# A change to a kernel

A Trainium2 kernel in raw Bass. Each change is traced through the code before it is run; then its result is given, and at the end why.

## The inputs

From the reference program:

~~~python
D_MODEL = 1024
BATCH = 1
SEQ = 2048
DEPTH = 2
GRID_W = 64
CTX_LEN = 256
HEAD_DIM = 64
N_Q_HEADS = 12
N_KV_HEADS = 4
Q_PER_KV = N_Q_HEADS // N_KV_HEADS
ATTN_W = N_Q_HEADS * HEAD_DIM
KV_W = N_KV_HEADS * HEAD_DIM
ROPE_THETA = 10000.0
ROPE_PAIRS = HEAD_DIM // 4
Q_BLOCK = 128
N_FGROUPS = 4
FGROUP_W = 64
FNET_W = N_FGROUPS * FGROUP_W
EVEN_MIX_W = ATTN_W + FNET_W
EVEN_IN_W = 2 * ATTN_W + 2 * KV_W + 2 * FNET_W
EVEN_SPLITS = [ATTN_W, 2 * ATTN_W, 2 * ATTN_W + KV_W, 2 * ATTN_W + 2 * KV_W, 2 * ATTN_W + 2 * KV_W + FNET_W]
MLSTM_HEADS = 4
MLSTM_HEAD_DIM = 256
MLSTM_W = MLSTM_HEADS * MLSTM_HEAD_DIM
CHUNK = 128
N_GATES = 4 * MLSTM_HEADS
ODD_IN_W = 5 * MLSTM_W + N_GATES
ODD_SPLITS = [MLSTM_W, 2 * MLSTM_W, 3 * MLSTM_W, 4 * MLSTM_W, 5 * MLSTM_W]
N_EVEN = (DEPTH + 1) // 2
N_ODD = DEPTH // 2
ALPHA = (2.0 * DEPTH) ** 0.25
BETA = (8.0 * DEPTH) ** -0.25
EPS = 1e-6
kernel_name = 'hybrid_gqa_fnet_mlstm_prefix_dit'
_drawn_inputs = setup_inputs
def setup_inputs(seed: int = 0) -> dict:
    key = jax.random.key(seed)
    ks = jax.random.split(key, 17)
    nrm = lambda k, shape, std: jax.random.normal(k, shape, jnp.float32) * std
    lin = jnp.linspace(3.0, 6.0, MLSTM_HEADS, dtype=jnp.float32)
    zer = jnp.zeros((MLSTM_HEADS,), jnp.float32)
    gate_base = jnp.concatenate([zer, lin, zer, lin])
    return {
        'x': nrm(ks[0], (BATCH, SEQ, D_MODEL), 1.0),
        'c': nrm(ks[1], (BATCH, D_MODEL), 1.0),
        'ctx': nrm(ks[2], (BATCH, CTX_LEN, D_MODEL), 1.0),
        'c_ctx': nrm(ks[3], (D_MODEL,), 1.0),
        'ada_w': nrm(ks[4], (DEPTH, D_MODEL, 3 * D_MODEL), 0.5 * D_MODEL ** -0.5),
        'ada_b': nrm(ks[5], (DEPTH, 3 * D_MODEL), 0.02),
        'post_ln_gain': 1.0 + nrm(ks[6], (DEPTH, D_MODEL), 0.02),
        'post_ln_bias': nrm(ks[7], (DEPTH, D_MODEL), 0.02),
        'even_w_in': nrm(ks[8], (N_EVEN, D_MODEL, EVEN_IN_W), D_MODEL ** -0.5),
        'even_q_gain': 1.0 + nrm(ks[9], (N_EVEN, HEAD_DIM), 0.02),
        'even_k_gain': 1.0 + nrm(ks[10], (N_EVEN, HEAD_DIM), 0.02),
        'even_f_gain': 1.0 + nrm(ks[11], (N_EVEN, N_FGROUPS, FGROUP_W), 0.02),
        'even_w_fmix': nrm(ks[12], (N_EVEN, N_FGROUPS, FGROUP_W, FGROUP_W), FGROUP_W ** -0.5),
        'even_w_out': nrm(ks[13], (N_EVEN, EVEN_MIX_W, D_MODEL), BETA * EVEN_MIX_W ** -0.5),
        'odd_w_in': nrm(ks[14], (N_ODD, D_MODEL, ODD_IN_W), D_MODEL ** -0.5),
        'odd_gate_bias': gate_base + nrm(ks[15], (N_ODD, N_GATES), 0.1),
        'odd_w_out': nrm(ks[16], (N_ODD, MLSTM_W, D_MODEL), BETA * MLSTM_W ** -0.5),
    }
def setup_inputs(seed=0):
    import zlib
    import numpy as np
    out = dict(_drawn_inputs(seed))
    spreads = {}
    factors = {'even_q_gain': 8.0, 'even_k_gain': 8.0, 'even_f_gain': 21.807}
    for name, (base, spread) in spreads.items():
        noise = np.random.default_rng([zlib.crc32(name.encode()), seed]).standard_normal(out[name].shape)
        drawn = base * np.exp(spread * noise) if base else spread * noise
        out[name] = __import__('jax').numpy.asarray(drawn.astype(out[name].dtype))
    for name, factor in factors.items():
        out[name] = (out[name] * factor).astype(out[name].dtype)
    return out
~~~

## The kernel

This version passes the check below. Parts that the changes do not touch are left out, as marked.

~~~python
from contextlib import ExitStack
import numpy as np
import concourse.bass as bass
from concourse import mybir
F32 = mybir.dt.float32
F32R = mybir.dt.float32r
ALU = mybir.AluOpType
ACT = mybir.ActivationFunctionType
AX = mybir.AxisListType
P = 128
D = 1024
KD = D // P
SEQ, CTX = 2048, 256
T = SEQ + CTX
NT = T // P
# ... lines 16 to 18 left out
HD = 64
NQ, NKV = 12, 4
QPK = NQ // NKV
QW, KVW, FW = NQ * HD, NKV * HD, 256
MH, MD = 4, 256
W0_COLS = 2560
W1_COLS = 5 * D
CH = 512
EPS = 1e-6
ALPHA = 4.0 ** 0.25
MASKED = 1e30
C_QK, C_V, C_U, C_GATE = 0, QW + KVW, QW + 2 * KVW, QW + 2 * KVW + FW
C1_K, C1_V, C1_Q, C1_O, C1_Z = (i * D for i in range(5))
# ... lines 32 to 38 stand in the diff
    def sb(self, name, shape, dt=F32):
        return self.stack.enter_context(self.nc.sbuf_tensor(name, shape, dt))
    def ps(self, name, shape=(P, 512)):
        return self.stack.enter_context(self.nc.psum_tensor(name, list(shape), F32))
    def sem(self, name, count=None):
        new = [self.nc.alloc_semaphore(name if count is None else f"{name}{i}") for i in range(count or 1)]
        self.sems += new
        return new[0] if count is None else new
# ... lines 47 to 58 left out
    def __init__(self, eng, sem, base=0):
        self.eng, self.sem, self.base, self.n = eng, sem, base, 0
# ... lines 61 to 65 left out
def modulation(nc, m, a, s, keep):
# ... lines 67 to 72 left out
    cols = m.sb("mod_cols", [P, 2, 16, 2])
# ... lines 74 to 93 left out
    with nc.Block() as block:
        @block.sync
        def _(sp):
            sp.dma_start(ct[:], a["c_cols"]).then_inc(small, 16)
            sp.dma_start(bcol[:], a["ada_b_cols"]).then_inc(small, 16)
            for l in range(2):
                sp.dma_start(brow[:, l, :], a["ada_b"][l:l + 1, 2 * D:3 * D].broadcast_to([P, D])).then_inc(small, 16)
            for n in range(2 * NCH):
                l, c = n // NCH, n % NCH
                if n >= 2:
                    sp.wait_ge(*used[n - 2])
                sp.dma_start(wbuf[:, n % 2], a["ada_w"][l, :, c * CH:(c + 1) * CH].rearrange("(k p) n -> p k n", p=P)).then_inc(w_ld[n % 2], 16)
        @block.scalar
        def _(act):
            act.wait_ge(small, 64)
            nc.scalar.activation(sil[:], ct[:], ACT.Silu).then_inc(silu_done, 1)
            for n, (l, src, h) in enumerate(rows):
                act.wait_ge(row_done, n + 1)
                act.dma_start(s["gates"][l * 2 + src, :, h * CH:(h + 1) * CH], gate[:, n, :]).then_inc(st, 16)
            act.wait_ge(st, 16 * len(rows))
        @block.vector
        def _(dve):
# ... lines 116 to 119 left out
            for l in range(2):
                dve.wait_ge(*used[l * NCH + 3])
                nc.vector.tensor_tensor(cols[:, l], pcol[:, 0:32].rearrange("p (t s) -> p t s", s=2),
                                        bcol[:, l, :].unsqueeze(2).broadcast_to([P, 16, 2]), ALU.add).then_inc(col_done, 1)
                dve.wait_ge(col_done, PER_LAYER * l + 1)
                nc.vector.tensor_scalar(cols[:, l, 8:16], cols[:, l, 8:16], 1.0, None, ALU.add).then_inc(col_done, 1)
                dve.wait_ge(col_done, PER_LAYER * l + 2)
                for which in range(2):
                    v = cols[:, l, 8 * which:8 * which + 8, :]
                    nc.vector.tensor_copy(keep["mod"][:, l, which, CT:NT, :], v[:, :, 0].unsqueeze(1).broadcast_to([P, LT, KD])).then_inc(col_done, 1)
                    nc.vector.tensor_copy(keep["mod"][:, l, which, 0:CT, :], v[:, :, 1].unsqueeze(1).broadcast_to([P, CT, KD])).then_inc(col_done, 1)
# ... lines 131 to 136 left out
        def _(pe):
            pe.wait_ge(rows_done, 2)
            nr = 0
            for n in range(2 * NCH):
                l, c = n // NCH, n % NCH
                pe.wait_ge(w_ld[n % 2], 16 * (n // 2 + 1))
                if c < 4:
                    if l == 1 and c == 0:
                        pe.wait_ge(col_done, 1)
                    for j in range(4):
                        t = 4 * c + j
                        for k in range(KD):
                            mm = nc.tensor.matmul(pcol[:, 2 * t:2 * t + 2], wbuf[:, n % 2, k, j * P:(j + 1) * P], sil[:, k, :],
                                                  start=(k == 0), stop=(k == KD - 1))
                    mm.then_inc(col_mm, 1)
                else:
                    for src in range(2 - l):
                        if nr >= 2:
                            pe.wait_ge(row_done, nr - 1)
                        for k in range(KD):
                            mm = nc.tensor.matmul(prow[nr % 2][:], sil_row[:, src, k, :], wbuf[:, n % 2, k, :], start=(k == 0), stop=(k == KD - 1))
                        mm.then_inc(row_mm, 1)
                        nr += 1
    m.end()
def normalised(nc, m, layer, x_src, mod, h_hi, h_lo, first, count, ident, w_src, wbuf):
# ... lines 162 to 179 left out
    with nc.Block() as block:
        @block.sync
        def _(sp):
            with sp.Fori(0, count // 2) as v:
                for p in range(2):
                    sp.wait_ge(x_used[p], v)
                    sp.dma_start(x[:, p, :], x_src[bass.ds((2 * v + p + first) * P, P), :]).then_inc(x_ld[p], 16)
        @block.vector
        def _(dve):
# ... lines 189 to 209 left out
            def body(n, p, v):
                statistics(n + 1, 1 - p, v + p)
                modulate(n, p, v)
                normalise(n + 1, 1 - p, v + p)
# ... lines 214 to 218 left out
            def weights_low(i):
                part = slice(i * PIECE, (i + 1) * PIECE)
# ... lines 221 to 250 left out
        def _(act):
# ... lines 252 to 255 left out
            def body(n, p, v):
                act.wait_ge(mcol_done, n + 1)
                act.wait_ge(tr_done[p], v + 1)
                act.wait_ge(lo_done[p], v)
                for k in range(KD // 2, KD):
                    ins = nc.scalar.activation(hf[:, p, k, :], tp[p][:, k // 4, (k % 4) * P:(k % 4 + 1) * P],
                                               ACT.Identity, bias=mcol[:, p, 0, k:k + 1], scale=mcol[:, p, 1, k:k + 1])
                ins.then_inc(hf2_done[p], 1)
                act.wait_ge(hf_done[p], v + 1)
                act.wait_ge(hf2_done[p], v + 1)
                nc.scalar.activation(h_hi[:, :, n, :], hf[:, p], ACT.Copy).then_inc(hi_done[p], 1)
# ... lines 267 to 270 left out
            for n in range(2 * HALF, count):
                body(n, n % 2, n // 2)
                if n % 2 == 0:
                    part = slice((n // 2 - HALF) * PIECE, (n // 2 - HALF + 1) * PIECE)
                    nc.scalar.activation(whi[:, 0, part], wst[:, part], ACT.Copy).then_inc(first_w_hi, 1)
        @block.tensor
        def _(pe):
            with pe.Fori(0, count // 2) as v:
                for p in range(2):
                    pe.wait_ge(x_used[p], v + 1)
                    pe.wait_ge(hf_done[p], v)
                    pe.wait_ge(hf2_done[p], v)
                    for k in range(KD):
                        tr = nc.tensor.transpose(tp[p][:, k // 4, (k % 4) * P:(k % 4 + 1) * P], xn[:, p, k * P:(k + 1) * P], ident[:])
                    tr.then_inc(tr_done[p], 1)
# ... lines 286 to 289 left out
def projected(nc, m, tag, w_src, out, h_hi, h_lo, wbuf, chunks, first, tiles, gates=None, ahead=0):
    wst, whi, wlo = wbuf
    nt = len(tiles)
    NS = nt // 2
    stage = m.sb(tag + "stage", [P, NS, CH])
    acc = [m.ps(tag + f"acc{i}") for i in range(NS)]
    w_ld, hi_done, lo_done = m.sem(tag + "w_ld"), m.sem(tag + "w_hi"), m.sem(tag + "w_lo")
    used = m.sem(tag + "w_used", 2)
    mm_done, out_done, stored = m.sem(tag + "mm", NS), m.sem(tag + "out", NS), m.sem(tag + "stored", NS)
# ... lines 299 to 318 left out
    with nc.Block() as block:
        @block.sync
        def _(sp):
            def store(c, v, p):
                for j in range(nt):
                    q = j % NS
                    sp.wait_ge(out_done[q], 2 * c + j // NS + 1)
                    sp.dma_start(out[(first + tiles[j]) * P:(first + tiles[j] + 1) * P, bass.ds((c + c0) * CH, CH)], stage[:, q, :]).then_inc(stored[q], 16)
            over_chunks(sp, store)
            for q in range(NS):
                sp.wait_ge(stored[q], 16 * 2 * nch)
        @block.scalar
        def _(act):
            if gates is not None:
                act.dma_start(wg[:], wg_src).then_inc(g_ld, 16)
                act.dma_start(gbias[:], gbias_src).then_inc(g_ld, 16)
            def load(c, v, p):
                act.wait_ge(lo_done, c - 1)
                act.dma_start(wst[:], w_src[:, bass.ds((c + c0) * CH, CH)].rearrange("(k p) n -> p k n", p=P)).then_inc(w_ld, 16)
                act.wait_ge(w_ld, 16 * c)
                act.wait_ge(used[p], v)
                nc.scalar.activation(whi[:, p], wst[:], ACT.Copy).then_inc(hi_done, 1)
            over_loads(act, load)
        @block.gpsimd
        def _(pool):
            def split(c, v, p):
                pool.wait_ge(w_ld, 16 * c)
                pool.wait_ge(hi_done, c)
                nc.gpsimd.tensor_tensor(wlo[:, p], wst[:], whi[:, p].bitcast(F32), ALU.subtract).then_inc(lo_done, 1)
            over_loads(pool, split)
        @block.vector
        def _(dve):
# ... lines 351 to 358 left out
            def out_of_psum(c, v, p):
                for j in range(nt):
# ... lines 361 to 366 left out
                    nc.vector.tensor_copy(stage[:, q, :], acc[q][:]).then_inc(out_done[q], 1)
            over_chunks(dve, out_of_psum)
        @block.tensor
        def _(pe):
            if gates is not None:
                pe.wait_ge(g_split, 2)
                for i, (t0, n) in enumerate(spans):
                    if i >= 2:
                        pe.wait_ge(g_out, i - 1)
                    for k in range(KD):
                        mm = split_mm(nc, gacc[i % 2][:, 0:n * P], wg_hi[:, k, :], wg_lo[:, k, :],
                                      h_hi[:, k, t0:t0 + n, :].rearrange("p t n -> p (t n)"), h_lo[:, k, t0:t0 + n, :].rearrange("p t n -> p (t n)"),
                                      k == 0, k == KD - 1)
                    mm.then_inc(g_mm, 1)
            def products(c, v, p):
                pe.wait_ge(lo_done, c)
                for j in range(nt):
                    q = j % NS
                    pe.wait_ge(out_done[q], 2 * c + j // NS)
                    for k in range(KD):
                        mm = split_mm(nc, acc[q][:], h_hi[:, k, tiles[j], :], h_lo[:, k, tiles[j], :], whi[:, p, k, :], wlo[:, p, k, :], k == 0, k == KD - 1)
                    mm.then_inc(mm_done[q] if j < nt - 1 else used[p], 1)
            over_chunks(pe, products)
def projections(nc, m, a, s, keep, layer, graw):
    ncols = (W0_COLS, W1_COLS)[layer]
    x_src, w_src, out = ((a["x"], a["w0"], s["proj0"]), (s["x1"], a["w1"], s["proj1"]))[layer]
    for part, (first, count) in enumerate(PARTS):
# ... lines 394 to 398 left out
        normalised(nc, m, layer, x_src, keep["mod"], h_hi, h_lo, first, count, keep["ident"], w_src, wbuf)
# ... lines 400 to 419 left out
def over_turns(eng, count, before, body, after=None):
# ... lines 421 to 435 left out
def heads(nc, m, a, s, keep, kres, vres):
# ... lines 437 to 445 left out
    gf = m.sb("hd_gf", [P, FW])
    half, eps = m.sb("hd_half", [P, C_GATE // HD]), m.sb("hd_eps", [P, C_GATE // HD])
    prod = m.sb("hd_prod", [P, 4, NHD, 32])
    rot = m.sb("hd_rot", [P, 2, NHD, HD])
    parts = m.sb("hd_parts", [P, NQ + 2 * NKV, P], F32R)
    qt = m.sb("hd_qt", [P, 2, NQ, P], F32R)
    NGR = (NQ + 2 * NKV) // 4
    tp = [m.ps(f"hd_tp{i}") for i in range(NGR)]
    const, ld, ones_done = m.sem("hd_const"), m.sem("hd_ld", 2), m.sem("hd_ones")
    raw_used, un_done = m.sem("hd_raw_used", 2), m.sem("hd_un_done", 2)
    vhi_done, un_half = m.sem("hd_vhi", 2), m.sem("hd_un_half")
    sq_done, ss_done, rs_done, ready = m.sem("hd_sq_done"), m.sem("hd_ss_done"), m.sem("hd_rs_done"), m.sem("hd_ready")
    chain, nrm_done, prod_done, rot_done = (m.sem("hd_" + x) for x in ("chain", "nrm_done", "prod_done", "rot_done"))
    hi_done, lo_done = m.sem("hd_hi_done"), m.sem("hd_lo_done")
    tr_done, tr_out, stored, un_stored = m.sem("hd_tr", NGR), m.sem("hd_tr_out", NGR), m.sem("hd_stored", 2), m.sem("hd_un_stored", 2)
    ident = keep["ident"]
    bq = C_QK + D
    with nc.Block() as block:
        @block.sync
        def _(sp):
            sp.dma_start(gq[:], a["qk_gain"].broadcast_to([P, D])).then_inc(const, 16)
            sp.dma_start(gf[:], a["f_gain"].broadcast_to([P, FW])).then_inc(const, 16)
            with sp.Fori(0, NT // 2) as v:
                for p in range(2):
                    t = 2 * v + p
                    sp.wait_ge(vhi_done[p], v)
                    sp.wait_ge(raw_used[p], v)
                    sp.wait_ge(un_done[p], v)
                    sp.dma_start(raw[:, p, :], s["proj0"][bass.ds(t * P, P), 0:C_GATE]).then_inc(ld[p], 16)
                    sp.dma_start(rope[:, p], a["rope"][bass.ds(t * P, P)]).then_inc(ld[p], 16)
        @block.scalar
        def _(act):
            def squares(n, p, v):
                act.wait_ge(ld[p], 32 * v + 32)
                act.wait_ge(ss_done, n)
                nc.scalar.activation(sq[:], raw[:, p, :], ACT.Square).then_inc(sq_done, 1)
            def values_high(n, p, v):
                nc.scalar.activation(vres[:, n, :, 0:HD], raw[:, p, C_V:C_U].rearrange("p (h d) -> p h d", d=HD), ACT.Copy).then_inc(vhi_done[p], 1)
            def high_part(n, p, v):
# ... lines 485 to 487 left out
                nc.scalar.activation(parts[:, 0:NHD, 0:HD], rot[:, p], ACT.Copy).then_inc(hi_done, 1)
                nc.scalar.activation(parts[:, NQ:NHD, HD:P], rot[:, p, NQ:NHD, :], ACT.Copy).then_inc(hi_done, 1)
            def out_of_psum(n, p, v):
                for g in range(NGR):
# ... lines 492 to 494 left out
                    rows = slice(0, HD if g == 4 else P)
                    src = tp[g][rows].rearrange("p (h n) -> p h n", n=P)
                    dst = qt[:, p, 4 * g:4 * g + 4, :] if g < 3 else kres[rows, 4 * (g - 3):4 * (g - 3) + 4, bass.ds(n * P, P)]
                    nc.scalar.activation(dst, src, ACT.Copy).then_inc(tr_out[g], 1)
# ... lines 499 to 507 left out
            def body(n, p, v):
                high_part(n, p, v)
                tile(squares, NT, n, p, v, 2)
                tile(values_high, NT, n, p, v, 1)
                out_of_psum(n, p, v)
            over_turns(act, NT, before, body)
            for p in range(2):
                act.wait_ge(stored[p], 16 * (NT // 2))
                act.wait_ge(un_stored[p], 16 * (NT // 2))
        @block.gpsimd
# ... lines 518 to 523 stand in the diff
                for p in range(2):
                    n = 2 * v + p
                    pool.wait_ge(ss_done, n + 1)
                    nc.gpsimd.tensor_tensor(rs[:], ss[:], eps[:], ALU.add).then_inc(ready, 1)
                    pool.wait_ge(ready, n + 3)
# ... lines 529 to 540 left out
        def _(dve):
            nc.vector.memset(kres[HD:P, NKV:, :].bitcast(F32), 0.0).then_inc(ones_done, 1)
            dve.wait_ge(ones_done, 1)
            nc.vector.memset(kres[HD:HD + 1, NKV:, :].bitcast(F32), 1.0).then_inc(ones_done, 1)
            dve.wait_ge(const, 32)
            nc.vector.tensor_scalar(gq[:, QW:], gq[:, QW:], float(HD) ** 0.5, None, ALU.mult).then_inc(const, 1)
            nc.vector.tensor_scalar(gf[:], gf[:], float(HD) ** 0.5, None, ALU.mult).then_inc(const, 1)
            dve.wait_ge(const, 34)
            K = 3
            def sums(n, p, v):
                dve.wait_ge(sq_done, n + 1)
                dve.wait_ge(rs_done, n)
                nc.vector.tensor_reduce(ss[:], sq[:].rearrange("p (h d) -> p h d", d=HD), AX.X, ALU.add).then_inc(ss_done, 1)
# ... lines 554 to 575 left out
            def before():
                sums(0, 0, 0)
                norms(0, 0, 0)
            def body(n, p, v):
                tile(sums, NT, n, p, v, 1)
                rotation(n, p, v)
                tile(norms, NT, n, p, v, 1)
                low_part(n, p, v)
            over_turns(dve, NT, before, body)
        @block.tensor
        def _(pe):
            with pe.Fori(0, NT // 2) as v:
                for p in range(2):
                    n = 2 * v + p
                    pe.wait_ge(lo_done, 3 * n + 3)
                    for g in range(NGR):
                        pe.wait_ge(tr_out[g], n)
                        for i in range(4):
                            tr = nc.tensor.transpose(tp[g][:, i * P:(i + 1) * P], parts[:, 4 * g + i, :].bitcast(F32), ident[:])
                        tr.then_inc(tr_done[g], 1)
def attention(nc, m, a, s, keep, kres, vres, tag, q0, nq, nb, nk):
    W = nq * P
    NP, NB = nk // 2, QPK * nb
    LAT = NP > 1
    TOTAL = NKV * NB
    RING, QB = 6, 2 if LAT else TOTAL
    U = 3 if LAT else 1
    C = NP // U
    SL = 384 if LAT else nk * P
    NX = nq * nk * P // (2 * SL)
    SLOTS = ((0, 4), (4, 9), (9, 12)) if LAT else ((0, 0),)
    qa, qb = m.sb(tag + "qa", [P, QB, W], F32R), m.sb(tag + "qb", [P, QB, W], F32R)
# ... lines 608 to 626 stand in the diff
    def over_blocks(eng, body):
        if not LAT:
            for n in range(TOTAL):
                body(n // NB, n, n, n, (n + 1) // NB)
            return
        V = NB // 2
        for g in range(NKV):
            for p in range(2):
                body(g, NB * g + p, p, V * g, g)
            with eng.Fori(1, V - 1) as v:
                for p in range(2):
                    body(g, v * 2 + (NB * g + p), p, v + V * g, g)
            for p in range(2):
                n = NB * g + NB - 2 + p
                body(g, n, p, n // 2, g + p if n < TOTAL - 1 else None)
    use = lambda n, v: (v if LAT else 0)
    pair = lambda p, j: (NP * p + j) % RING
    prev_p = lambda p, back: (p - back) % 2 if LAT else p - back
# ... lines 645 to 651 stand in the diff
                sp.dma_start(qa[:, p, :].bitcast(F32), s["q"][bass.ds(h, 1), :, cols].rearrange("h p n -> p (h n)")).then_inc(q_ld[p], 16)
                sp.dma_start(qb[0:HD, p, :].bitcast(F32), s["q"][bass.ds(h, 1), 0:HD, cols].rearrange("h p n -> p (h n)")).then_inc(q_ld[p], 16)
            def row(n, p):
                sp.wait_ge(negm_done, n + 1)
                if fixed(n) and n == 0:
                    sp.wait_ge(zero_done, 1)
                for i in range(nq):
                    sp.dma_start(qb[HD:HD + 1, p, i * P:(i + 1) * P].bitcast(F32), negm[:, p, i:i + 1].bitcast(F32)).then_inc(row_ld[p], 16)
            def store(n, p):
                sp.wait_ge(o_done, n + 1)
                h = n // nb
                rows = bass.ds((q0 + (n % nb) * nq) * P, W)
# ... lines 664 to 667 left out
            if not LAT:
                for n in range(1, TOTAL):
                    row(n, n)
            def body(g, n, p, v, nxt):
                if LAT and nxt is not None:
                    row(n + 1, 1 - p)
                    if not (fixed(n) and n + 2 >= TOTAL):
                        sp.wait_ge(st_mm, (n + 1) * NP)
                        load(n + 2, p)
                if not (fixed(n) and n == 0):
                    store(n - 1, prev_p(p, 1))
            over_blocks(sp, body)
            store(TOTAL - 1, TOTAL - 1)
            for i in range(2):
                sp.wait_ge(stored[i], 16 * (TOTAL // 2))
        @block.scalar
        def _(act):
            def weights(n, p, j):
                k = n * NP + j
# ... lines 687 to 706 stand in the diff
                for j in range(NP):
# ... lines 708 to 736 stand in the diff
            V.memset(qb[HD:P].bitcast(F32), 0.0).then_inc(zero_done, 1)
            def maxima(n, p, x):
                dve.wait_ge(sx_mm, n * NX + x + 1)
                if x == 0 and not (fixed(n) and n == 0):
                    dve.wait_ge(negm_done, n)
                if LAT:
                    V.tensor_reduce(mx[:, x:x + 1], sx[:, :, 0:SL], AX.XY, ALU.max).then_inc(sx_max, 1)
                else:
                    V.tensor_reduce(mx[:], sx[:, :, 0:SL], AX.X, ALU.max).then_inc(sx_max, 1)
            def bias(n, p, v):
                dve.wait_ge(sx_max, (n + 1) * NX)
# ... lines 748 to 763 stand in the diff
                dve.wait_ge(rden_done, n + 1)
                if not (fixed(n) and n < 2):
                    dve.wait_ge(stored[p % 2], v * 16)
                V.tensor_tensor(o[:, p % 2], fo[:, 0:nq * (HD + 1)].rearrange("p (s d) -> p s d", s=nq)[:, :, 0:HD],
                                rden[:].unsqueeze(2).broadcast_to([P, nq, HD]), ALU.mult).then_inc(o_done, 1)
# ... lines 769 to 792 stand in the diff
                if nxt is not None:
                    bias(n + 1, 1 - p, v + p)
            for n in range(1 if LAT else TOTAL):
                for x in range(NX):
# ... lines 797 to 805 stand in the diff
            mm = nc.tensor.matmul
            def high_scores(n, p, v, g, x):
                if x == 0:
                    pe.wait_ge(q_ld[p], (v + 1) * 32 if LAT else 32)
                if not (fixed(n) and n == 0 and x == 0):
                    pe.wait_ge(sx_max, n * NX + x)
                for h in range(2):
                    if LAT:
# ... lines 814 to 816 left out
                    y = mm(sx[:, h, 0:SL], qa[:, p, i * P:(i + 1) * P], kres[:, g, lo:lo + SL], start=True, stop=True)
                y.then_inc(sx_mm, 1)
            def scores(g, n, p, v, j):
                k = n * NP + j
                if j == 0:
                    pe.wait_ge(row_ld[p], (v + 1) * (16 * nq) if LAT else 16 * nq)
                if not (fixed(k) and k < 2):
                    pe.wait_ge(e_done, k - 1)
                dst = st[(NP * p + j) % 2]
                for t in range(2):
                    keys = slice((2 * j + t) * P, (2 * j + t + 1) * P)
                    mm(dst[:, t, 0:W], kres[:, g, keys], qa[:, p, :], start=True, stop=False)
                    y = mm(dst[:, t, 0:W], kres[:, NKV + g, keys], qb[:, p, :], start=False, stop=True)
                y.then_inc(st_mm, 1)
            def values(g, n, p, j):
                pe.wait_ge(e_done, n * NP + j + 1)
# ... lines 833 to 849 stand in the diff
                last_g = (n - 1) // NB if fixed(n) else g
                if not LAT:
                    scores(g, n, p, 0, 0)
                    if started:
                        values(last_g, n - 1, p - 1, 0)
# ... lines 855 to 857 left out
                for u in range(U):
                    if u == 0 and started:
                        for j in range(NP - C, NP):
# ... lines 861 to 864 left out
                    at = SLOTS[u][0]
                    for c in range(C):
                        if nxt is not None:
                            high_scores(n + 1, 1 - p, v + p, nxt, at + c)
                        scores(g, n, p, v, u * C + c)
                    if u < 2 and nxt is not None:
                        high_scores(n + 1, 1 - p, v + p, nxt, at + C)
                    if u == 1:
                        if started:
# ... lines 874 to 881 stand in the diff
            over_blocks(pe, body)
            n = TOTAL - 1
            if LAT:
                for j in range(NP - C, NP):
                    values(NKV - 1, n, 1, j)
# ... lines 887 to 891 left out
class OutWeights:
# ... lines 893 to 897 left out
    def signals(self, m):
        self.ld, self.hi, self.lo = (m.sem(self.tag + x) for x in ("ld", "hi", "lo"))
    def load(self, eng, k):
        eng.wait_ge(self.lo, k)
        eng.dma_start(self.wst[:], self.w[bass.ds(k * P, P), :]).then_inc(self.ld, 16)
    def high_part(self, act, k):
        act.wait_ge(self.ld, k * 16 + 16)
        self.nc.scalar.activation(self.whi[:, k, :], self.wst[:], ACT.Copy).then_inc(self.hi, 1)
# ... lines 906 to 908 left out
def fourier(nc, m, a, s, keep, out_weights):
# ... lines 910 to 919 left out
    pg, py, po = m.ps("fo_pg"), [m.ps(f"fo_py{i}") for i in range(2)], [m.ps(f"fo_po{i}") for i in range(2)]
    ld, chain, z_done = m.sem("fo_ld"), m.sem("fo_chain"), m.sem("fo_z_done")
# ... lines 922 to 925 left out
    with nc.Block() as block:
        @block.sync
        def _(sp):
            sp.dma_start(head_tab[:], a["dft_head"].rearrange("c p n -> p c n")).then_inc(ld, 16)
            sp.dma_start(mix[:], a["fmix"].rearrange("c p n -> p c n")).then_inc(ld, 16)
            sp.dma_start(u[:], s["un"].rearrange("(t p) n -> p t n", p=P)).then_inc(ld, 16)
            for tab, (_, _, name) in zip(tabs, jobs):
                sp.dma_start(tab[:], a[name]).then_inc(ld, 16)
            for k in range(KD):
                out_weights.load(sp, k)
            for n, (j, R, r, _, _) in enumerate(outs):
                sp.wait_ge(o_out, n + 1)
                rows = s["four"][0:CTX] if j == 0 else s["four"][CTX:T]
                sp.dma_start(rows.rearrange("(m r) c -> r m c", r=R)[r], o[:, n % 2, :]).then_inc(stored[n % 2], 16)
            for i in range(2):
                sp.wait_ge(stored[i], 16 * (len(outs) // 2))
        @block.gpsimd
        def _(pool):
            for k in range(KD):
                out_weights.low_part(pool, k)
        @block.vector
        def _(dve):
            dve.wait_ge(ld, 80)
# ... lines 949 to 976 left out
        def _(act):
            for k in range(KD):
                out_weights.high_part(act, k)
            act.wait_ge(g_mm, 1)
            nc.scalar.activation(g12[:], pg[:].rearrange("p (c h n) -> p c h n", c=2, h=2), ACT.Copy).then_inc(g_done, 1)
            for n in range(len(outs)):
                act.wait_ge(y_mm, n + 1)
                if n >= 2:
                    act.wait_ge(o_mm, n - 1)
                nc.scalar.activation(yt[:, n % 2], py[n % 2][:].rearrange("p (c n) -> p c n", c=4), ACT.Copy).then_inc(y_out, 1)
        @block.tensor
        def _(pe):
            pe.wait_ge(ld, 80)
            for c in range(2):
                for h in range(2):
                    mm = nc.tensor.matmul(pg[:, (2 * c + h) * P:(2 * c + h + 1) * P], head_tab[:, c, :], mix[:, h, :], start=True, stop=True)
            mm.then_inc(g_mm, 1)
            pe.wait_ge(z_done, 1)
            def mixed(n):
# ... lines 996 to 1000 left out
                for h in range(2):
                    for c in range(2):
                        mm = nc.tensor.matmul(po[n % 2][:, h * P:(h + 1) * P], yt[:, n % 2, 2 * h + c, :], g12[:, c, h, :], start=(c == 0), stop=(c == 1))
                mm.then_inc(o_mm, 1)
            for n, (j, R, r, slot, conj) in enumerate(outs):
# ... lines 1006 to 1011 left out
                for h in range(2):
                    cols = slice(h * P, (h + 1) * P)
                    for c, terms in enumerate((((re, co), (im, si)), ((re, si), (nim, co)))):
# ... lines 1015 to 1017 left out
                        for i, (lhs, rhs) in enumerate(terms):
                            mm = nc.tensor.matmul(dst, lhs[:, cols], rhs, start=(i == 0), stop=(i == len(terms) - 1))
                mm.then_inc(y_mm, 1)
# ... lines 1021 to 1023 left out
def mixer_out(nc, m, a, s, keep, layer, out, out_weights):
# ... lines 1025 to 1042 left out
    tp, acc = [m.ps(tag + f"tp{i}", (P, 2, 512)) for i in range(2)], [m.ps(tag + f"acc{i}", (P, 2, 512)) for i in range(2)]
    const = m.sem(tag + "const")
    in_ld, x_ld, y_done, x_used = m.sem(tag + "in_ld", 2), m.sem(tag + "x_ld", 2), m.sem(tag + "y_done", 2), m.sem(tag + "x_used", 2)
    sg_done, tr_done, hi_done, lo_done = m.sem(tag + "sg_done"), m.sem(tag + "tr"), m.sem(tag + "hi"), m.sem(tag + "lo")
    mm_done, chain, var_done, rstd_done = m.sem(tag + "mm"), m.sem(tag + "chain"), m.sem(tag + "var"), m.sem(tag + "rstd_d")
# ... lines 1048 to 1051 left out
    with nc.Block() as block:
        @block.sync
        def _(sp):
            sp.dma_start(gain[:], a["post_gain"][layer:layer + 1].broadcast_to([P, D])).then_inc(const, 16)
            sp.dma_start(beta[:], a["post_bias"][layer:layer + 1].broadcast_to([P, D])).then_inc(const, 16)
            for i in range(2 if L0 else 1):
                sp.dma_start(gate[:, i, :], s["gates"][2 * layer + i]).then_inc(const, 16)
# ... lines 1059 to 1075 left out
            def body(n, p, v):
                tile(inputs, N, n, p, v, 2)
                residual(n, p, v)
            over_turns(sp, N, before, body)
        @block.scalar
        def _(act):
            act.wait_ge(const, 16 * (4 if L0 else 3))
# ... lines 1083 to 1088 left out
            def high_part(n, p, v):
# ... lines 1090 to 1092 left out
                nc.scalar.activation(y_hi[:, p], tp[p][:].rearrange("p a (k n) -> p (a k) n", n=P), ACT.Copy).then_inc(hi_done, 1)
# ... lines 1094 to 1097 left out
            def body(n, p, v):
                tile(gates, N, n, p, v, 2)
                tile(high_part, N, n, p, v, 1)
            over_turns(act, N, before, body)
        @block.gpsimd
        def _(pool):
# ... lines 1104 to 1106 left out
            pool.wait_ge(const, 16 * (4 if L0 else 3))
# ... lines 1108 to 1126 left out
            def body(n, p, v):
                tile(gated, N, n, p, v, 2)
                tile(post, N, n, p, v, -1)
# ... lines 1130 to 1133 left out
        def _(dve):
            dve.wait_ge(const, 16 * (4 if L0 else 3))
            K = 3
            def post(n, p, v):
# ... lines 1138 to 1141 left out
                nc.vector.tensor_tensor(r[:], acc[p][:].rearrange("p a n -> p (a n)"), gate[:, kind, :], ALU.mult).then_inc(acc_out, 1)
# ... lines 1143 to 1177 left out
            def body(n, p, v):
                tile(gated, N, n, p, v, 2)
                tile(low_part, N, n, p, v, 1)
                tile(post, N, n, p, v, -1)
            over_turns(dve, N, before, body, lambda: post(N - 1, 1, N // 2 - 1))
        @block.tensor
        def _(pe):
            def products(n, p):
# ... lines 1186 to 1188 left out
                for h in range(2):
                    for k in range(KD):
                        mm = split_mm(nc, acc[p][:, h, :], y_hi[:, p, k, :], y_lo[:, p, k, :], whi[:, k, h * CH:(h + 1) * CH], wlo[:, k, h * CH:(h + 1) * CH], k == 0, k == KD - 1)
                mm.then_inc(mm_done, 1)
# ... lines 1193 to 1197 left out
                    tr = nc.tensor.transpose(tp[p][:, k // 4, (k % 4) * P:(k % 4 + 1) * P], y[:, p, k * P:(k + 1) * P], keep["ident"][:])
                tr.then_inc(tr_done, 1)
            def body(n, p, v):
                tile(turned, N, n, p, v, 1)
                products(n, p)
            over_turns(pe, N, lambda: turned(0, 0, 0), body)
    m.end()
def gate_rows(nc, m, a, keep, graw, mrow, cols, dec):
    R = NR
# ... lines 1207 to 1215 left out
    ld, ready, v_done, s_done = m.sem("gr_ld"), m.sem("gr_ready"), m.sem("gr_v"), m.sem("gr_s")
# ... lines 1217 to 1222 left out
    with nc.Block() as block:
        @block.sync
        def _(sp):
            sp.dma_start(sel[:], a["sel"]).then_inc(ld, 16)
        @block.gpsimd
        def _(pool):
            for t in (arrs[0], arrs[1], mrow, decr):
                nc.gpsimd.memset(t[:], 0.0).then_inc(ready, 1)
        @block.scalar
        def _(act):
            nc.scalar.activation(tmp[:], graw[64:64 + R, :], ACT.Abs).then_inc(s_done, 1)
            act.wait_ge(s_done, 1)
            nc.scalar.activation(tmp[:], tmp[:], ACT.Exp, scale=-1.0).then_inc(s_done, 1)
            act.wait_ge(s_done, 2)
            nc.scalar.activation(tmp[:], tmp[:], ACT.Ln, bias=1.0).then_inc(s_done, 1)
            for n, (dst, sc) in enumerate(((arrs[0][64:64 + R, :], 1.0), (arrs[1][0:R, :], 1.0), (arrs[1][64:64 + R, :], -1.0), (decr[0:R, :], 1.0))):
                act.wait_ge(diff_done, n + 1)
                nc.scalar.activation(dst, dst, ACT.Exp, scale=sc).then_inc(s_done, 1)
        @block.vector
        def _(dve):
# ... lines 1243 to 1284 left out
            for n, (i, t0, w) in enumerate(blocks):
                dve.wait_ge(tr_done, n + 1)
                src = tp[n % 2][:, 0:w * P].rearrange("p (t g r) -> p t g r", g=4, r=32)
                for t in range(w):
                    V.tensor_copy(cols[:, t0 + t, i], src[:, t, :, 0:MH]).then_inc(tr_out, 1)
# ... lines 1290 to 1292 left out
        def _(pe):
            out_n = 0
            for n, (i, t0, w) in enumerate(blocks):
                if n == 0:
                    pe.wait_ge(scaled, 1)
                if i == 1 and t0 == 0:
                    pe.wait_ge(s_done, 6)
                if n >= 2:
                    pe.wait_ge(tr_out, sum(b[2] for b in blocks[:n - 1]))
                for t in range(w):
                    tr = nc.tensor.transpose(tp[n % 2][:, t * P:(t + 1) * P], arrs[i][:, (t0 + t) * P:(t0 + t + 1) * P], keep["ident"][:])
                tr.then_inc(tr_done, 1)
            pe.wait_ge(s_done, 7)
            pe.wait_ge(ld, 16)
            for r in range(2 * MH):
                mm = nc.tensor.matmul(pd[:, r * NT:(r + 1) * NT], sel[:, r, :], decr[:], start=True, stop=True)
            mm.then_inc(d_mm, 1)
def mlstm(nc, m, a, s, keep, mrow, cols, dec, out_weights):
# ... lines 1311 to 1327 left out
    const, ready = m.sem("ml_const"), m.sem("ml_ready")
    ld = [[m.sem(f"ml_ld{d}{p}") for p in range(2)] for d in range(2)]
# ... lines 1330 to 1340 left out
    with nc.Block() as block:
        @block.sync
        def _(sp):
            sp.dma_start(sel[:], a["sel"]).then_inc(const, 16)
            sp.dma_start(mask[:], a["mask"].rearrange("d p n -> p d n")).then_inc(const, 16)
            sp.wait_ge(ready, 2)
            def load(d, p, c, with_q):
                rows = bass.ds(c * P, P)
                sp.dma_start(kb[:, d, p, :], s["proj1"][rows, C1_K:C1_K + D]).then_inc(ld[d][p], 16)
                sp.dma_start(vb[:, d, p, :, 0:MD], s["proj1"][rows, C1_V:C1_V + D].rearrange("p (h n) -> p h n", n=MD)).then_inc(ld[d][p], 16)
                if with_q:
                    sp.dma_start(qb[:, d, p, :], s["proj1"][rows, C1_Q:C1_Q + D]).then_inc(ld[d][p], 16)
# ... lines 1353 to 1362 left out
        def _(pool):
            nc.gpsimd.memset(vb[:, :, :, :, MD:MD + 1], 1.0).then_inc(ready, 1)
            nc.gpsimd.memset(vb[:, :, :, :, MD + 1:VC], 0.0).then_inc(ready, 1)
            def weighted(u, base, ldv, cv):
                p, d, hh = U[u]
                pool.wait_ge(ld[d][p], ldv)
# ... lines 1369 to 1389 left out
        def _(act):
            with act.Fori(0, TURNS) as v:
                b = NU * v
                def evacuate(u):
                    act.wait_ge(tr_done, b + u + 1)
                    act.wait_ge(st_mm, b + max(u - 1, 0))
                    nc.scalar.activation(qkt[:, u % 2], tp[u % 2][:].rearrange("p (k n) -> p k n", n=P), ACT.Copy).then_inc(tr_out, 1)
# ... lines 1397 to 1402 left out
                def from_state(u):
# ... lines 1404 to 1406 left out
                    nc.scalar.activation(inter[:, u % 2, :], pst[:, 0:VC], ACT.Copy, scale=ccol[:, p, d, 1, d, hh:hh + 1]).then_inc(inter_done, 1)
# ... lines 1408 to 1418 left out
        def _(dve):
            V = nc.vector
            V.memset(state[:], 0.0).then_inc(up_half, 1)
            def columns(p, d, c, seen):
                dve.wait_ge(up_done, seen)
                V.tensor_copy(ccol[:, p, d], cols[:, c]).then_inc(col_done, 1)
# ... lines 1425 to 1473 left out
        def _(pe):
            mm = nc.tensor.matmul
# ... lines 1476 to 1484 left out
            pe.wait_ge(const, 32)
            with pe.Fori(0, TURNS) as v:
                b = NU * v
                def turned(u):
                    p, d, hh = U[u]
                    pe.wait_ge(ld[d][p], 48 * v + 80)
                    pe.wait_ge(tr_out, b + max(u - 1, 0))
                    for k, src in enumerate((qb, qb, kb, kb)):
                        x = nc.tensor.transpose(tp[u % 2][:, k * P:(k + 1) * P], src[:, d, p, hh * MD + (k % 2) * P:hh * MD + (k % 2 + 1) * P], keep["ident"][:])
# ... lines 1494 to 1553 left out
def tables():
# ... lines 1555 to 1564 left out
    for name, length in (("dft_lat", SEQ), ("dft_ctx", CTX)):
        R = length // P
        p, r, mm = np.arange(P)[:, None, None], np.arange(R)[None, :, None], np.arange(P)[None, None, :]
# ... lines 1568 to 1580 left out
def program(nc, a, out):
# ... lines 1582 to 1594 left out
    keep = {}
    for name, shape in (("mod", [P, 2, 2, NT, KD]), ("ident", [P, P])):
        keep[name] = m.all.enter_context(nc.sbuf_tensor("keep_" + name, shape, F32))
# ... lines 1598 to 1600 left out
        def _(sp):
            sp.dma_start(keep["ident"][:], a["ident"]).then_inc(setup, 16)
            sp.wait_ge(setup, 16)
    modulation(nc, m, a, s, keep)
    projections(nc, m, a, s, keep, 0, None)
    kres, vres = m.sb("kres", [P, 2 * NKV, T], F32R), m.sb("vres", [P, NT, NKV, VW])
# ... lines 1607 to 1625 left out
    mrow, cols, dec = m.sb("mrow", [P, T]), m.sb("cols", [P, NT, 2, 4, MH]), m.sb("dec", [P, 2 * MH, NT])
# ... lines 1627 to 1647 left out
~~~

## The check

Each version is built for the chip and then run in the instruction-level simulator with its race detector on. The run must end, and the outputs must be finite and agree with the reference within bounds. A version can fail by a data race, a semaphore race, a deadlock, NaN or inf, wrong values, a read of memory that it has not written, or a refusal by the build. The simulator fills memory that was never written with NaN and refuses most reads of bytes that still belong to an earlier tile.

## Change 1, to the kernel above

~~~diff
--- before.py
+++ after.py
@@ -32,7 +32,7 @@
 NR = 36
 DIR_ROW = (0, 32)
 PARTS = ((0, 10), (10, 8))
-VW = HD
+VW = HD + 1
 class Memory:
     def __init__(self, nc):
         self.nc, self.stack, self.all, self.sems = nc, ExitStack(), ExitStack(), []
@@ -518,6 +518,7 @@
         def _(pool):
             nc.gpsimd.memset(half[:], -0.5).then_inc(ready, 1)
             nc.gpsimd.memset(eps[:], HD * EPS).then_inc(ready, 1)
+            nc.gpsimd.memset(vres[:, :, :, HD:HD + 1], 1.0).then_inc(ones_done, 1)
             pool.wait_ge(ready, 2)
             pool.wait_ge(const, 34)
             with pool.Fori(0, NT // 2) as v:
@@ -608,19 +609,16 @@
     e = m.sb(tag + "e", [P, RING, 2, W])
     mx = m.sb(tag + "mx", [P, NX if LAT else nq])
     negm = m.sb(tag + "negm", [P, QB, nq], F32R)
-    acc_d, acc_p = m.sb(tag + "acc_d", [P, 2, W]), m.sb(tag + "acc_p", [P, 2, W])
-    asum, ot = m.sb(tag + "asum", [P, 2, W]), m.sb(tag + "ot", [P, 2, W])
+    ot = m.sb(tag + "ot", [VW, 2, W])
     rden = m.sb(tag + "rden", [P, nq])
     o = m.sb(tag + "o", [P, 2, nq, HD])
-    fold, ones = m.sb(tag + "fold", [P, P]), m.sb(tag + "ones", [P, 1])
     st = [m.ps(tag + f"st{i}", (P, 2, 512)) for i in range(2)]
     sx = m.ps(tag + "sx", (P, 2, 512))
     acc, fo = m.ps(tag + "acc"), m.ps(tag + "fo")
-    fold_ld, ones_done, zero_done = m.sem(tag + "fold_ld"), m.sem(tag + "ones"), m.sem(tag + "zero")
+    zero_done = m.sem(tag + "zero")
     q_ld, row_ld = m.sem(tag + "q_ld", QB), m.sem(tag + "row_ld", QB)
     sx_mm, sx_max, negm_done = m.sem(tag + "sx_mm"), m.sem(tag + "sx_max"), m.sem(tag + "negm")
     st_mm, e_done, pv_mm = m.sem(tag + "st_mm"), m.sem(tag + "e"), m.sem(tag + "pv_mm")
-    add_d, add_p, comb_done, asum_done = (m.sem(tag + x) for x in ("add_d", "add_p", "comb", "asum"))
     ot_done, fold_mm, rden_done, o_done = (m.sem(tag + x) for x in ("ot", "fold_mm", "rden", "o"))
     stored = m.sem(tag + "stored", 2)
     fixed = lambda n: isinstance(n, int)
@@ -645,7 +643,6 @@
     with nc.Block() as block:
         @block.sync
         def _(sp):
-            sp.dma_start(fold[:], a["fold"]).then_inc(fold_ld, 16)
             def load(n, p):
                 h = n // nb
                 cols = bass.ds((q0 + (n % nb) * nq) * P, W)
@@ -687,20 +684,12 @@
                 act.wait_ge(st_mm, k + 1)
                 if not (fixed(k) and k < RING):
                     act.wait_ge(pv_mm, k - RING + 1)
-                    if not LAT:
-                        act.wait_ge(asum_done, k - RING + 1)
-                    else:
-                        old, b = (j - RING, n) if j >= RING else (j + NP - RING, n - 1)
-                        if old % 3 == 2:
-                            act.wait_ge(add_p, b * 2 + (2 if old == 8 else 1))
-                        else:
-                            act.wait_ge(add_d, b * 5 + (1, 1, 0, 2, 3, 0, 4, 5)[old])
                 nc.scalar.activation(e[:, pair(p, j), :, :], st[(NP * p + j) % 2][:, :, 0:W], ACT.Exp).then_inc(e_done, 1)
             def out(n, p):
                 act.wait_ge(pv_mm, (n + 1) * NP)
                 if not (fixed(n) and n < 2):
                     act.wait_ge(fold_mm, n - 1)
-                nc.scalar.activation(ot[:, p % 2, :], acc[:, 0:W], ACT.Copy).then_inc(ot_done, 1)
+                nc.scalar.activation(ot[:, p % 2, :], acc[0:VW, 0:W], ACT.Copy).then_inc(ot_done, 1)
             def body(g, n, p, v, nxt):
                 if not (fixed(n) and n == 0):
                     out(n - 1, prev_p(p, 1))
@@ -708,29 +697,6 @@
                     weights(n, p, j)
             over_blocks(act, body)
             out(TOTAL - 1, TOTAL - 1)
-        @block.gpsimd
-        def _(pool):
-            nc.gpsimd.memset(ones[:], 1.0).then_inc(ones_done, 1)
-            def sums(n, p):
-                pool.wait_ge(e_done, n * NP + 6)
-                if not (fixed(n) and n == 0):
-                    pool.wait_ge(asum_done, n)
-                nc.gpsimd.tensor_tensor(acc_p[:], e[:, pair(p, 2)], e[:, pair(p, 5)], ALU.add).then_inc(add_p, 1)
-                pool.wait_ge(e_done, n * NP + 9)
-                pool.wait_ge(add_p, n * 2 + 1)
-                nc.gpsimd.tensor_tensor(acc_p[:], acc_p[:], e[:, pair(p, 8)], ALU.add).then_inc(add_p, 1)
-                pool.wait_ge(add_d, n * 5 + 5)
-                pool.wait_ge(add_p, n * 2 + 2)
-                nc.gpsimd.tensor_tensor(acc_p[:], acc_p[:], acc_d[:], ALU.add).then_inc(comb_done, 1)
-                pool.wait_ge(comb_done, n + 1)
-                if not (fixed(n) and n < 2):
-                    pool.wait_ge(fold_mm, n - 1)
-                nc.gpsimd.tensor_tensor(asum[:, p % 2, :], acc_p[:, 0, :], acc_p[:, 1, :], ALU.add).then_inc(asum_done, 1)
-            def body(g, n, p, v, nxt):
-                if LAT:
-                    sums(n, p)
-            if LAT:
-                over_blocks(pool, body)
         @block.vector
         def _(dve):
             V = nc.vector
@@ -748,16 +714,6 @@
                 if not (fixed(n) and n < QB):
                     dve.wait_ge(row_ld[p], v * (16 * nq))
                 V.tensor_reduce(negm[:, p, :], mx[:].rearrange("p (s c) -> p s c", s=nq), AX.X, ALU.max, negate=True).then_inc(negm_done, 1)
-            def add(n, p, i):
-                j = (1, 3, 4, 6, 7)[i]
-                dve.wait_ge(e_done, n * NP + j + 1)
-                if i == 0:
-                    if not (fixed(n) and n == 0):
-                        dve.wait_ge(comb_done, n)
-                    V.tensor_tensor(acc_d[:], e[:, pair(p, 0)], e[:, pair(p, 1)], ALU.add).then_inc(add_d, 1)
-                else:
-                    dve.wait_ge(add_d, n * 5 + i)
-                    V.tensor_tensor(acc_d[:], acc_d[:], e[:, pair(p, j)], ALU.add).then_inc(add_d, 1)
             def norm(n, p, v):
                 dve.wait_ge(fold_mm, n + 1)
                 V.reciprocal(rden[:], fo[:, 0:nq * (HD + 1)].rearrange("p (s d) -> p s d", s=nq)[:, :, HD]).then_inc(rden_done, 1)
@@ -769,24 +725,12 @@
             def body(g, n, p, v, nxt):
                 started = not (fixed(n) and n == 0)
                 if not LAT:
-                    dve.wait_ge(e_done, n + 1)
-                    if n >= 2:
-                        dve.wait_ge(fold_mm, n - 1)
-                    V.tensor_tensor(asum[:, p % 2, :], e[:, pair(p, 0), 0, :], e[:, pair(p, 0), 1, :], ALU.add).then_inc(asum_done, 1)
                     if started:
                         norm(n - 1, p - 1, (n - 1) // 2)
                     return
                 for u in range(U):
-                    if u == 0 and started:
-                        add(n - 1, 1 - p, 3)
-                        add(n - 1, 1 - p, 4)
-                    if u == 1:
-                        add(n, p, 0)
-                    if u == 2:
-                        add(n, p, 1)
-                        add(n, p, 2)
-                        if started:
-                            norm(n - 1, 1 - p, v - 1 + p)
+                    if u == 2 and started:
+                        norm(n - 1, 1 - p, v - 1 + p)
                     if nxt is not None:
                         for x in range(*SLOTS[u]):
                             maxima(n + 1, 1 - p, x)
@@ -797,9 +741,6 @@
                     maxima(n, n, x)
                 bias(n, n, 0)
             over_blocks(dve, body)
-            if LAT:
-                add(TOTAL - 1, 1, 3)
-                add(TOTAL - 1, 1, 4)
             norm(TOTAL - 1, TOTAL - 1, (TOTAL - 1) // 2)
         @block.tensor
         def _(pe):
@@ -833,17 +774,14 @@
                 if j == 0 and not (fixed(n) and n == 0):
                     pe.wait_ge(ot_done, n)
                 for t in range(2):
-                    y = mm(acc[t * HD:(t + 1) * HD, 0:W], vres[:, 2 * j + t, g, :], e[:, pair(p, j), t, :], start=(j == 0), stop=(j == NP - 1))
+                    y = mm(acc[0:VW, 0:W], vres[:, 2 * j + t, g, :], e[:, pair(p, j), t, :], start=(j == 0 and t == 0), stop=(j == NP - 1 and t == 1))
                 y.then_inc(pv_mm, 1)
             def folded(n, p):
                 pe.wait_ge(ot_done, n + 1)
-                pe.wait_ge(asum_done, n + 1)
                 if not (fixed(n) and n == 0):
                     pe.wait_ge(o_done, n)
                 for i in range(nq):
-                    at, cols = i * (HD + 1), slice(i * P, (i + 1) * P)
-                    mm(fo[:, at:at + HD], ot[:, p % 2, cols], fold[:, 0:HD], start=True, stop=True)
-                    y = mm(fo[:, at + HD:at + HD + 1], asum[:, p % 2, cols], ones[:], start=True, stop=True)
+                    y = nc.tensor.transpose(fo[:, i * VW:(i + 1) * VW], ot[:, p % 2, i * P:(i + 1) * P], keep["ident"][0:VW, 0:VW])
                 y.then_inc(fold_mm, 1)
             def body(g, n, p, v, nxt):
                 started = not (fixed(n) and n == 0)
@@ -874,8 +812,6 @@
                             folded(n - 1, 1 - p)
                         if nxt is not None:
                             high_scores(n + 1, 1 - p, v + p, nxt, at + C + 1)
-            pe.wait_ge(fold_ld, 16)
-            pe.wait_ge(ones_done, 1)
             for n in range(1 if LAT else TOTAL):
                 for x in range(NX):
                     high_scores(n, n, 0, n // NB, x)
~~~

### Trace

1. The diff, hunk by hunk.
 - `VW = HD + 1`: `vres` becomes [128, 18, 4, 65].
 - `heads`, gpsimd: a third memset, on `vres[:, :, :, HD:HD + 1]`, incrementing `ones_done`.
 - `attention` allocations: `acc_d`, `acc_p`, `asum`, `fold`, `ones` and their semaphores go; `ot` becomes [65, 2, W].
 - sync: the `fold` load goes.
 - scalar: waits on `asum_done`, `add_p`, `add_d` go; `out` copies `acc[0:VW, 0:W]`.
 - gpsimd block goes.
 - vector: `add` and the `asum` sum go; `norm` stays at u == 2.
 - tensor: `values` writes 65 rows of `acc` in one group; `folded` becomes a transpose into `fo`; two leading waits go.

2. Space. `vres` grows by 18·4·4 = 288 bytes per partition in `heads`. Attention loses several [P, 2, W] buffers, so its total falls. No sum is needed.

3. The value matmul. The stationary operand is `vres[:, 2j+t, g, :]`, 128 partitions by 65 columns; the moving operand is `e[:, pair(p, j), t, :]`, 128 by W, with W at most 512 by the `acc` bank. Output is 65 partitions from 0. Previously each t had its own 64-partition half and its own start flag. Now t = 0 at j = 0 carries start, every later product adds, and t = 1 at j = NP − 1 carries stop. For NP = 1, that is start on t = 0 and stop on t = 1. One start per group clears the bits in quadrants 0 to 2, so both halves add up correctly. Row 64 is the sum of e over keys if column 64 of `vres` holds 1.0.

4. Who writes column 64 before it is read? The new memset does, over all partitions, tiles and heads. `values_high` writes only `0:HD`, so the two writes share no bytes. The reads come in `attention`, inside a later `nc.Block()`, while this write is in the block of `heads`. The bytes are covered. The order within `heads` still has to be examined through the semaphore.

5. The transpose. Input `ot[:, p % 2, i*P:(i+1)*P]` is 65 by 128, identity `keep["ident"][0:VW, 0:VW]` is 65 by 65, output `fo[:, i*65:(i+1)*65]` is 128 by 65. All are fp32. `norm` reads `s d` with d = 65: index HD is the denominator and 0:HD the values, so the layout agrees. `keep["ident"]` is loaded in `program` with `sp.wait_ge(setup, 16)`, so the removed `fold` load leaves nothing unwritten.

6. Does the slot reuse of `e` lose a wait? Its only reader now is `values`. The writer keeps `act.wait_ge(pv_mm, k - RING + 1)`. For k = 6 this asks for 1, the product of pair 0; for k = 20 it asks for 15, pair 14. The last reader of each slot is covered.

7. The `ot`, `acc` and `fo` chain. `out(n)` waits `pv_mm >= (n+1)*NP`; `values` at j = 0 waits `ot_done >= n` before overwriting `acc`. `out` for n ≥ 2 waits `fold_mm >= n - 1`, so the `ot` half of n − 2 has been transposed. `folded(n)` waits `ot_done >= n + 1` and `o_done >= n`, so `fo` and `rden` of n − 1 are finished. `norm` waits `fold_mm >= n + 1`. First trip n = 0: out at `pv_mm` = NP, transpose at `ot_done` = 1, norm at `fold_mm` = 1. Nothing in this chain needs a removed increment, so neither a stall nor an unordered access shows.

8. Removed semaphores. `asum_done`, `add_d`, `add_p`, `comb_done`, `fold_ld` and the attention's `ones_done` were incremented only by removed lines, and the printed waits on them are removed too. The lines of `body` left out on tensor cannot be seen; none of them is altered.

9. The added gpsimd instruction and its semaphore. `ones_done` in `heads` is `m.sem("hd_ones")`, one semaphore. Its printed users on vector are:
 `nc.vector.memset(kres[HD:P, NKV:, :].bitcast(F32), 0.0).then_inc(ones_done, 1)`
 `dve.wait_ge(ones_done, 1)`
 `nc.vector.memset(kres[HD:HD + 1, NKV:, :].bitcast(F32), 1.0).then_inc(ones_done, 1)`
 Before the change, only the first memset could raise the count to 1 before that wait. Now gpsimd adds `nc.gpsimd.memset(vres[:, :, :, HD:HD + 1], 1.0).then_inc(ones_done, 1)`. Can that increment come first?

10. Nothing holds gpsimd back: the three memsets stand before `pool.wait_ge(ready, 2)`, and no wait precedes them in the block. The vector memset covers 4·2304 = 9216 fp32 elements per partition; by the Trainium skill's VectorE page a memset takes one cycle per element, so about 9.6 µs at 0.96 GHz. The gpsimd memset writes 18·4 = 72 elements per partition. Its increment can easily land first. Then `ones_done` is 1 with the zero fill still running, and `dve.wait_ge(ones_done, 1)` passes.

11. What does that wait protect? Row 64 of `kres[:, NKV:, :]`: zeroed by the first memset, then set to 1.0 by the second. Both touch partition 64, heads 4 to 7, all 2304 columns. With the wait met by gpsimd, the second write has no completion order after the first. Queue order on vector gives issue order, and the Trainium skill's VectorE page says its DRAIN gap is no data-visibility fence, so the semaphore is the ordering. The value 1 can now be reached by either of two unordered increments on two engines.

12. Would the opposite order cure it? If the vector memset finishes first, the wait passes properly, but the increment of gpsimd remains unordered with the wait. The ambiguity is there on every schedule. Whether left-out lines wait on `ones_done` too cannot be told, and it is not needed.

13. Weighing. The attention rewrite closes: shapes, groups, slots and semaphore counts agree. The fault is in `heads`: an existing wait for 1 on `ones_done` gained a second producer. The semaphore race is met first; the overlapping writes to row 64 of `kres` follow from it as a data race. Values might even come out right in the simulator, but the race detector should object. The forecast is a failure by a semaphore race.

Verdict before the run: it fails with a semaphore race (chance of passing: 5 in 100).

### Result

The version failed with a semaphore race.

~~~text
SemaphoreRace: DVE (I-3830) waits for semaphore $103 hd_ones >= 1, which can be met by DVE (I-3828) (incremented it to 1) and also by Pool (I-3778) (incremented it to 2): on hardware the wait may pass after either.
~~~

## Trying a fix

Steps 9 to 11 found this fault: the Pool increment is I-3778, the first DVE memset I-3828 and the wait I-3830, on `hd_ones >= 1`. The `vres` memset needs its own semaphore, which also keeps the old counts for any left-out wait on `ones_done`.

~~~diff
--- before.py
+++ after.py
@@ -453,4 +453,5 @@
     tp = [m.ps(f"hd_tp{i}") for i in range(NGR)]
     const, ld, ones_done = m.sem("hd_const"), m.sem("hd_ld", 2), m.sem("hd_ones")
+    vone_done = m.sem("hd_vone")
     raw_used, un_done = m.sem("hd_raw_used", 2), m.sem("hd_un_done", 2)
     vhi_done, un_half = m.sem("hd_vhi", 2), m.sem("hd_un_half")
@@ -519,5 +520,6 @@
             nc.gpsimd.memset(half[:], -0.5).then_inc(ready, 1)
             nc.gpsimd.memset(eps[:], HD * EPS).then_inc(ready, 1)
-            nc.gpsimd.memset(vres[:, :, :, HD:HD + 1], 1.0).then_inc(ones_done, 1)
+            nc.gpsimd.memset(vres[:, :, :, HD:HD + 1], 1.0).then_inc(vone_done, 1)
+            pool.wait_ge(vone_done, 1)
             pool.wait_ge(ready, 2)
             pool.wait_ge(const, 34)
~~~

`hd_ones` again has only its two vector increments in the printed lines, so the wait for 1 can be met only by the zero fill. The new semaphore has one increment and one wait, both on gpsimd, so it cannot stall. The change removed more semaphores than this adds. The remaining risk is a fault that the early stop hid in the rewritten `attention`, where the traced counts, groups and shapes agree. A pass is likely. Chance of passing: 86 in 100.

The patched version passed the check.

The run confirms that the attention rewrite and the third memset pass once that memset has its own semaphore; the patched version was not run on a chip. The patch cures the fault and gives up no part of the change. The run does not show that its `pool.wait_ge(vone_done, 1)` is needed: no later printed line of `heads` reads that column.

## Why change 1 failed

The message reports an increment that the wait was not meant to count. Such an increment races with a wait for at least a count only when it is ordered neither after the wait nor after the increments that the wait counted, and the `vres` memset's increment was ordered after neither. Before the change, the printed lines let only the zero fill raise `hd_ones` to 1, since the second vector memset stands behind the wait.

The Trainium skill's VectorE page says the DRAIN is not a data-visibility fence and does not make a same-engine read-after-write safe. Here one write follows another, and whether a late zero can land over the ones was not run.

The trace in hindsight. Steps 9 to 11 decided it, and step 10's arithmetic holds: 9216 elements at 0.96 GHz are 9.6 µs, against 72 elements on gpsimd.

Its "Its increment can easily land first" is a possibility. In the reported run the vector increment came first, and the checker objected all the same, as step 12 foresaw.

The overlapping write of step 13 was not reported as a data race. The patched version leaves the attention rewrite as it was and passes, which settles for the simulator the doubt that step 8 left over the unseen lines of the tensor `body`.

To carry over. When an added instruction increments an existing semaphore, list every wait on that semaphore. For each, check that the new increment is one the wait is meant to count, or that it is ordered after the wait or after the increments that the wait counts.
